# A change to a kernel

A Trainium2 kernel in Tile for eight cores. Each change is traced through the code before it is run; then its result is given, and at the end why.

## The inputs

From the reference program:

~~~python
D_MODEL = 1024
BATCH = 1
SEQ = 512
DEPTH = 1
D_MIX = D_MODEL
ATTN_HEAD_DIM = 64
ATTN_HEADS = (D_MIX // 2) // ATTN_HEAD_DIM
ATTN_KV_HEADS = 2
ATTN_WIDTH = ATTN_HEADS * ATTN_HEAD_DIM
ATTN_KV_WIDTH = ATTN_KV_HEADS * ATTN_HEAD_DIM
WINDOW = 128
BLOCK = 128
ROPE_THETA = 10000.0
GLA_HEADS = 4
GLA_WIDTH = D_MIX - ATTN_WIDTH
GLA_DV = GLA_WIDTH // GLA_HEADS
GLA_DK = GLA_DV // 2
GLA_QK_WIDTH = GLA_HEADS * GLA_DK
GLA_GATE_RANK = 16
GLA_GATE_TAU = 16.0
GLA_CHUNK = 64
D_FF = 2816
PLE_DIM = 256
EPS = 1e-6
IN_SIZES = (ATTN_WIDTH, ATTN_KV_WIDTH, ATTN_KV_WIDTH,
            GLA_QK_WIDTH, GLA_QK_WIDTH, GLA_WIDTH, GLA_GATE_RANK, GLA_WIDTH)
D_IN = sum(IN_SIZES)
kernel_name = "hymba_swa_sink_gla_macaron_ple"
_drawn_inputs = setup_float32
def setup_float32(seed: int = 0) -> dict:
    key = jax.random.key(0)
    ks = jax.random.split(key, 24)
    L, D, F = DEPTH, D_MODEL, D_FF
    def w(k, shape, fan_in):
        return jax.random.normal(k, shape, jnp.float32) * (fan_in ** -0.5)
    def gain(k, shape):
        return 1.0 + 0.05 * jax.random.normal(k, shape, jnp.float32)
    return {
        "x": jax.random.normal(ks[0], (BATCH, SEQ, D), jnp.float32),
        "p": jax.random.normal(ks[1], (L, BATCH, SEQ, PLE_DIM), jnp.float32),
        "ffn1_norm": gain(ks[2], (L, D)),
        "ffn1_w_gate": w(ks[3], (L, D, F), D),
        "ffn1_w_up": w(ks[4], (L, D, F), D),
        "ffn1_w_down": w(ks[5], (L, F, D), F),
        "mix_norm": gain(ks[6], (L, D)),
        "w_in": w(ks[7], (L, D, D_IN), D),
        "q_norm": gain(ks[8], (L, ATTN_HEAD_DIM)),
        "k_norm": gain(ks[9], (L, ATTN_HEAD_DIM)),
        "attn_sinks": 0.5 * jax.random.normal(ks[10], (L, ATTN_HEADS), jnp.float32),
        "gla_w_gate_up": w(ks[11], (L, GLA_GATE_RANK, GLA_QK_WIDTH), GLA_GATE_RANK),
        "gla_b_gate": 0.1 * jax.random.normal(ks[12], (L, GLA_QK_WIDTH), jnp.float32),
        "gla_out_norm": gain(ks[13], (L, GLA_DV)),
        "w_out": w(ks[14], (L, D_MIX, D), D_MIX),
        "ffn2_norm": gain(ks[15], (L, D)),
        "ffn2_w_gate": w(ks[16], (L, D, F), D),
        "ffn2_w_up": w(ks[17], (L, D, F), D),
        "ffn2_w_down": w(ks[18], (L, F, D), F),
        "ple_gate_norm": gain(ks[19], (L, D)),
        "ple_w_gate": w(ks[20], (L, D, D), D),
        "ple_w_proj": w(ks[21], (L, PLE_DIM, D), PLE_DIM),
        "ple_norm": gain(ks[22], (L, D)),
    }
def setup_float32(seed=0):
    import zlib
    import numpy as np
    out = dict(_drawn_inputs(seed))
    spreads = {}
    factors = {'q_norm': 8.0,
     'k_norm': 8.0,
     'attn_sinks': 187.463,
     'gla_b_gate': 3.75,
     'gla_out_norm': 3.096,
     'ffn2_norm': 3.39,
     'ple_gate_norm': 20.548,
     'ple_norm': 8.035}
    for name, (base, spread) in spreads.items():
        noise = np.random.default_rng([zlib.crc32(name.encode()), seed]).standard_normal(out[name].shape)
        drawn = base * np.exp(spread * noise) if base else spread * noise
        out[name] = __import__('jax').numpy.asarray(drawn.astype(out[name].dtype))
    for name, factor in factors.items():
        out[name] = (out[name] * factor).astype(out[name].dtype)
    return out
def setup_inputs():
    return {k: jnp.asarray(v).astype(jnp.bfloat16) for k, v in setup_float32(0).items()}
~~~

## The kernel

This version passes the check below. Parts that the changes do not touch are left out, as marked.

~~~python
import numpy as np
import ml_dtypes
import concourse.bass as bass
from concourse import mybir
F32 = mybir.dt.float32
BF = mybir.dt.bfloat16
ALU = mybir.AluOpType
ACT = mybir.ActivationFunctionType
AX = mybir.AxisListType
DEP = mybir.DependencyInfo(mybir.DependencyClass.Sync, mybir.DependencyReason.DATA)
D, SEQ, F = 1024, 512, 2816
FS = F // 8
R = 64
H = 2
KEYS = (H + 1) * R
EPS = 1e-6
# ... lines 17 to 29 left out
CT = {}
# ... lines 31 to 35 left out
PT = {}
_o = 0
for _n, _w in (("cos", R), ("sin", R), ("cm", 8)):
    PT[_n] = (_o, _o + _w)
    _o += _w
PT_W = _o
def shared_table():
# ... lines 43 to 48 left out
    t[:, slice(*CT["hsum"])] = np.kron(np.eye(2), np.ones((64, 64))) / 64
    j, i = np.arange(R)[:, None], np.arange(R)[None]
    c = np.where(j <= i, 64 ** -0.5, 0.0)
    t[:, slice(*CT["causal"])] = np.tile(c, (2, 2))
# ... lines 53 to 56 left out
    t[:8, slice(*CT["sel"])] = sel.reshape(8, -1)
    return t.astype(ml_dtypes.bfloat16)
def core_tables():
# ... lines 60 to 62 left out
    for c in range(8):
        rows = R * c + np.arange(R)
        ang = rows[None].astype(np.float32) * inv.astype(np.float32)[:, None]
        cos, sin = np.cos(ang), np.sin(ang)
        t[c, :, slice(*PT["cos"])] = np.concatenate([cos, cos, cos, cos], 0)
        t[c, :, slice(*PT["sin"])] = np.concatenate([-sin, sin, -sin, sin], 0)
        t[c, :, slice(*PT["cm"])] = (np.arange(8) < c).astype(np.float32)
        q = R * c + np.arange(128) % R
        k = R * (c - H) + np.arange(KEYS)
# ... lines 72 to 80 left out
def body(tc, ins, outs, es):
    nc = tc.nc
    PE, V, S, P, SY = nc.tensor, nc.vector, nc.scalar, nc.gpsimd, nc.sync
    ii = {k: v[0] for k, v in ins.items() if k not in ("x", "p")}
    x, pin, out = ins["x"][0], ins["p"][0, 0], outs[0][0]
# ... lines 86 to 90 left out
    wk = es.enter_context(tc.sbuf_pool(name="wk", bufs=1))
    ps = es.enter_context(tc.psum_pool(name="ps", bufs=1))
    def mm(out, lhsT, rhs, start, stop, open_bank=False):
        return PE.matmul(out, lhsT=lhsT, rhs=rhs, start=start, stop=stop, skip_group_check=open_bank)
    def after(dma, dep):
        tc.add_manual_dep(dma.ins, dep.ins.name, DEP, reason="pace")
        return dma
    def bc(ap, shape):
        return ap.to_broadcast(shape)
    def psum(shape, dt=F32, tag="mx"):
        t = ps.tile([128, 2048 // (4 if dt == F32 else 2)], dt, tag=tag, name=tag, bufs=6 if tag == "ffn" else 2)
        n = int(np.prod(shape[1:]))
        v = t[0:shape[0], 0:n]
        if len(shape) == 3:
            v = v.rearrange("p (a b) -> p a b", b=shape[2])
        elif len(shape) == 4:
            v = v.rearrange("p (a b c) -> p a b c", b=shape[2], c=shape[3])
        return v
    def warm(dst, n, cols=512):
        for _ in range(n):
            mm(dst[:, 0:cols], lhsT=zer[:, 0:128], rhs=zer[:, 0:cols], start=True, stop=True)
    kTa = w.tile([128, H + 8, 2 * R + 128], BF, name="kTa")
    V.memset(kTa[:, 0:H, :], 0.0)
    zer = w.tile([128, 512], BF, name="zer")
    V.memset(zer[:], 0.0)
    stA = w.tile([128, 8, 256], BF, name="stA")
# ... lines 117 to 123 left out
    remote = [t[:] for l in recv for t in l] + [t[:] for t in nT2] + [t[:] for t in gat] + [kTa[:], stA[:], blA[:], rbuf[:]]
    cc = es.enter_context(tc.collective(replica_groups=[list(range(8))], shared_outs=remote, sems=18))
    sems = list(cc.sems)
    def bcast(dst, src, **kw):
        sem = sems.pop()
        inc = cc.remote_dma_broadcast_einops(dst, src, remote_sem=sem, **kw)
        cc.wait_inc(sem, inc, acquire=[dst])
    ct = w.tile([128, CT_W], BF, name="ct")
    sv1 = w.tile([8, 128], BF, name="sv1")
    xr = w.tile([128, 4, D], BF, name="xr", tag="wpg")
    wg, wu, wd = [], [], []
    for f in (1, 2):
        wg.append(w.tile([128, 8, FS], BF, name=f"wg{f}", tag="wg"))
        wu.append(w.tile([128, 8, FS], BF, name=f"wu{f}", tag="wu"))
        wd.append(w.tile([128, 3, D], BF, name=f"wd{f}", tag="wd"))
    S.dma_start(out=ct[:, 0:128], in_=tab[:, 0:128])
    S.dma_start(out=sv1[:], in_=ii["ffn1_norm"].rearrange("(k p) -> k p", p=128))
    nT1 = w.tile([128, 8, SEQ], BF, name="nT1", tag="wo")
    x_ = x.rearrange("(t p) c -> p t c", p=128)
    def w_k(f, k0, k1):
        for t, n in ((wg, "gate"), (wu, "up")):
            s = ii[f"ffn{f + 1}_w_{n}"].rearrange("(k p) c -> p k c", p=128)
            r = SY.dma_start(out=t[f][:, k0:k1, :], in_=s[:, k0:k1, :])
        return r
    def w_down(f):
        d_ = ii[f"ffn{f + 1}_w_down"]
# ... lines 150 to 155 left out
    pid = SY.partition_id()
    xo = w.tile([R, D], BF, name="xo")
    SY.dma_start(out=xo[:], in_=x[bass.ds(pid * R, R), :])
    pt = w.tile([128, PT_W], F32, name="pt")
    SY.dma_start(out=pt[:], in_=ctab[bass.ds(pid, 1), :, :].rearrange("a p c -> (a p) c"))
    SY.dma_start(out=ct[:, 128:], in_=tab[:, 128:])
    sv = w.tile([64, 128], BF, name="sv")
    P.memset(sv[:], 0.0)
    gains = ["mix_norm", "ffn2_norm", "ple_gate_norm", "ple_norm"]
    for i, n in enumerate(gains):
        P.dma_start(out=sv[8 * i:8 * i + 8, :], in_=ii[n].rearrange("(k p) -> k p", p=128))
    P.dma_start(out=sv[32:33, :], in_=ii["gla_out_norm"].unsqueeze(0))
    for half in range(2):
        P.dma_start(out=sv[33:34, half * 64:half * 64 + 64], in_=ii["q_norm"].unsqueeze(0))
        P.dma_start(out=sv[34:35, half * 64:half * 64 + 64], in_=ii["k_norm"].unsqueeze(0))
    sinks = w.tile([8, 1], BF, name="sinks")
    P.dma_start(out=sinks[:], in_=ii["attn_sinks"].unsqueeze(1))
    wgu = w.tile([17, 256], BF, name="wgu")
    P.dma_start(out=wgu[0:16, :], in_=ii["gla_w_gate_up"])
    P.dma_start(out=wgu[16:17, :], in_=ii["gla_b_gate"].unsqueeze(0))
    win = w.tile([128, 8, 2320], BF, name="win")
    win_ = ii["w_in"].rearrange("(k p) c -> p k c", p=128)
    paced = []
    gate = []
    def load(o, i, back=2):
        d = SY.dma_start(out=o, in_=i)
        if gate:
            after(d, gate.pop())
        if len(paced) >= back:
            after(d, paced[-back])
        paced.append(d)
    for k in range(0, 8, 2):
        load(win[:, k:k + 2, 512:1808], win_[:, k:k + 2, 512:1808])
    def load_ffn2_gu():
        for k in (0, 4):
            for t, n in ((wg, "gate"), (wu, "up")):
                s = ii[f"ffn2_w_{n}"].rearrange("(k p) c -> p k c", p=128)
                load(t[1][:, k:k + 4, :], s[:, k:k + 4, :])
    def load_ffn2_down():
        d_ = ii["ffn2_w_down"]
        load(wd[1][:, 0:2, :], d_[0:256, :].rearrange("(k p) c -> p k c", p=128))
        load(wd[1][0:96, 2, :], d_[256:352, :])
        for k in range(0, 8, 2):
            load(wpg[:, k:k + 2, :], wpg_[:, k:k + 2, :])
    def const(n, p0=0, p1=128):
        return ct[p0:p1, slice(*CT[n])]
    ident = const("ident")
    onesD = w.tile([128, 128], BF, name="onesD")
    V.memset(onesD[:], 1.0 / D)
    ones128 = w.tile([128, 128], BF, name="ones128")
    V.memset(ones128[:], 1.0 / 128)
    onef = w.tile([1, 1], F32, name="onef")
    V.memset(onef[:], 1.0)
    epsc = w.tile([128, 1], F32, name="epsc")
    V.memset(epsc[:], EPS)
# ... lines 211 to 213 left out
    gl = w.tile([32, R], BF, name="gl")
    V.memset(gl[:], 1.0)
    vpid = V.partition_id()
    warm(psum([128, 512], tag="ffn"), 7)
    S.preload_act_table_set(LNEXP)
    g1 = w.tile([128, 8], F32, name="g1")
    g1p = psum([128, 8], BF)
    PE.transpose(g1p, sv1[:], ident[0:8, 0:8])
    V.tensor_copy(out=g1[:], in_=g1p)
    def flip(k):
        tp = psum([128, 512], BF)
        for t in range(4):
            PE.transpose(tp[:, t * 128:(t + 1) * 128], xr[:, t, k * 128:(k + 1) * 128], ident)
        if k % 2:
            S.activation(out=nT1[:, k, :], in_=tp, func=ACT.Copy, scale=g1[:, k:k + 1])
        else:
            V.tensor_scalar(out=nT1[:, k, :], in0=tp, scalar1=g1[:, k:k + 1], scalar2=None, op0=ALU.mult)
    r1 = wk.tile([128, SEQ], F32, name="r1")
    ssq = w.tile([128, 4, 4], F32, name="ssq")
    ssx = w.tile([128, 4], F32, name="ssx")
    rxh = w.tile([128, 2, 4], BF, name="rxh")
    def row_stats(q):
        for t in range(4):
            xq = xr[:, t, 256 * q:256 * q + 256]
            junk = wk.tile([128, 256], BF, name=f"junk{t % 2}")
            if t % 2:
                S.activation(out=junk[:], in_=xq, func=ACT.Square, accum_out=ssq[:, t, q:q + 1])
            else:
                V.scalar_tensor_tensor(out=junk[:], in0=xq, scalar=1.0, in1=xq, op0=ALU.mult, op1=ALU.mult, accum_out=ssq[:, t, q:q + 1])
        if q < 3:
            return
        V.tensor_reduce(out=ssx[:], in_=ssq[:], op=ALU.add, axis=AX.X)
        S.activation(out=ssx[:], in_=ssx[:], func=ACT.Ln, scale=1.0 / D, bias=epsc[:, 0:1])
        S.activation(out=ssx[:], in_=ssx[:], func=ACT.Exp, scale=-0.5)
        V.tensor_copy(out=rxh[:, 0], in_=ssx[:])
        V.tensor_tensor(out=rxh[:, 1], in0=ssx[:], in1=rxh[:, 0], op=ALU.subtract)
    def row_bcast():
        rp = psum([128, SEQ])
        for t in range(4):
# ... lines 253 to 259 stand in the diff
            wt = (wg, wu)[i % 2][f]
            mm(gu[i][0:fw], lhsT=wt[:, k, i // 2 * 128:i // 2 * 128 + fw], rhs=rhs(k), start=k == 0, stop=k == 7)
        for k in range(split):
            if pre:
                pre(k)
            for i in range(6):
                step(i, k)
        if pre:
            for k in range(split, 8):
                pre(k)
        if mid:
            mid()
        rh = wk.tile([128, SEQ], F32, name="rh")
        P.tensor_scalar(out=rh[:], in0=r, scalar1=0.5, scalar2=None, op0=ALU.mult)
        S.preload_act_table_set("silu_and_others")
        hT = wk.tile([128, 3, SEQ], BF, name="hT")
        sgs = []
        def gated(ft):
            fw = FT[ft]
            V.tensor_tensor(out=hT[0:fw, ft, :], in0=sgs[ft][0:fw], in1=gu[2 * ft + 1][0:fw], op=ALU.mult)
        for ft, fw in enumerate(FT):
            for i in (2 * ft, 2 * ft + 1):
                for k in range(split, 8):
                    step(i, k)
            z = wk.tile([128, SEQ], F32, name=f"zf{ft % 2}")
            sg = wk.tile([128, SEQ], BF, name=f"sg{ft % 2}")
            sgs.append(sg)
            V.tensor_tensor(out=z[0:fw], in0=gu[2 * ft][0:fw], in1=r[0:fw], op=ALU.mult)
            S.activation(out=sg[0:fw], in_=z[0:fw], func=ACT.Silu)
            if ft:
                gated(ft - 1)
        gated(2)
        S.preload_act_table_set(LNEXP)
        dp = {}
        def down(d, fts):
            if d not in dp:
                dp[d] = psum([128, SEQ], tag="ffn")
            for ft in fts:
                fw = FT[ft]
# ... lines 299 to 304 stand in the diff
            ev = V.tensor_tensor(out=send[f][p][:, :, dd, :], in0=dp[d].rearrange("p (s r) -> p s r", r=R),
                                 in1=rh[:].rearrange("p (s r) -> p s r", r=R), op=ALU.mult)
            if dd:
                bcast(recv[f][p][:], send[f][p][:], rearrange="R p S d r -> S p R d r")
        return ev
    def rsqrt(out_ap, in_ap):
        S.activation(out=out_ap, in_=in_ap, func=ACT.Ln, bias=epsc[0:in_ap.shape[0], 0:1])
        S.activation(out=out_ap, in_=out_ap, func=ACT.Exp, scale=-0.5)
    done = [0]
    def pre1(k):
        if k == 0:
            flip(0)
        if k == 1:
            row_stats(0)
        if k in (1, 3, 5):
# ... lines 320 to 329 stand in the diff
    load(mk[:], mtab[bass.ds(pid, 1), :, :].rearrange("a p c -> (a p) c"))
    wo = w.tile([128, 8, D], BF, name="wo", tag="wo")
    wo_ = ii["w_out"]
    for half in range(2):
# ... lines 334 to 372 stand in the diff
            mm(acc, lhsT=ident, rhs=recv[f][p][:, s], start=s == 0, stop=s == 7)
        V.tensor_tensor(out=h[:, 2 * p:2 * p + 2, :], in0=acc, in1=resid[:, 2 * p:2 * p + 2, :], op=ALU.add)
    h1 = w.tile([128, 8, R], F32, name="h1")
# ... lines 376 to 381 stand in the diff
    b3 = psum([128, 6 * R], tag="ffn")
    b4 = psum([128, 4 * R], tag="ffn")
    kp, glp, gkp = b1[:, 0:R], b1[0:16, R:2 * R], b1[:, 2 * R:4 * R].rearrange("p (t r) -> p t r", r=R)
    gvp, vp = b2[:, 0:256], b2[:, 256:384]
    qp, gqp = b3[:, 0:4 * R].rearrange("p (t r) -> p t r", r=R), b3[:, 4 * R:].rearrange("p (t r) -> p t r", r=R)
    gop = b4.rearrange("p (t r) -> p t r", r=R)
    mixg = gain("mix_norm")
    def hpiece(p):
        reduced(0, p, xT, h1)
        for k in (2 * p, 2 * p + 1):
            S.activation(out=hg[:, k, :], in_=h1[:, k, :], func=ACT.Copy, scale=mixg[:, k:k + 1])
        S.activation(out=sq[:, 2 * p:2 * p + 2, :], in_=h1[:, 2 * p:2 * p + 2, :], func=ACT.Square)
    def lo(p):
# ... lines 395 to 500 stand in the diff
    V.tensor_tensor(out=kk[:], in0=gkp, in1=bc(rB.unsqueeze(1), [128, 2, R]), op=ALU.mult)
    V.scalar_tensor_tensor(out=xc[:], in0=gp2, scalar=-1.0, in1=xc[:], op0=ALU.mult, op1=ALU.max)
    Bc = wk.tile([128, 2, R], F32, name="Bc")
    V.tensor_tensor_scan(out=Bc[:].rearrange("p t r -> p (t r)"), data0=scan0[:].rearrange("p t r -> p (t r)"),
                         data1=xc[:].rearrange("p t r -> p (t r)"), initial=0.0, op0=ALU.mult, op1=ALU.add)
    mid = R // 2 - 1
    Bm = wk.tile([128, 2, R], F32, name="Bm")
    V.tensor_tensor(out=Bm[:], in0=Bc[:], in1=bc(Bc[:, :, mid:mid + 1], [128, 2, R]), op=ALU.subtract)
    V.tensor_scalar(out=Bm[:], in0=Bm[:], scalar1=-640.0, scalar2=640.0, op0=ALU.max, op1=ALU.min)
    bl = wk.tile([128, 4], BF, name="bl")
# ... lines 511 to 525 stand in the diff
    for half in range(2):
        hs = slice(64 * half, 64 * half + 64)
# ... lines 528 to 534 stand in the diff
        for t in range(2):
# ... lines 536 to 564 stand in the diff
    for i in range(2):
        sc = psum([128, 2, KW], tag="ffn")
        for j in range(2):
            g = 2 * i + j
# ... lines 569 to 585 stand in the diff
    PB = wk.tile([128, 2, 8], F32, name="PB")
    for t in range(2):
        V.tensor_tensor_scan(out=PB[:, t], data0=scan0[:, 0, 0:8], data1=BL[:, :, t], initial=0.0, op0=ALU.mult, op1=ALU.add)
    V.tensor_tensor(out=PB[:], in0=PB[:], in1=bc(PB[:, :, 7:8], [128, 2, 8]), op=ALU.subtract)
# ... lines 590 to 611 stand in the diff
            PE.transpose(ptp[:, 0, j * 128:(j + 1) * 128], prb[:, g, 0:128], ident)
            PE.transpose(ptp[0:64, 1, j * 128:(j + 1) * 128], prb[:, g, 128:KEYS], ident)
# ... lines 614 to 700 stand in the diff
    zp = psum([128, 8, R], tag="ffn")
    m3 = psum([128, R], tag="ffn")
    dorder = (0, 1, 4, 5, 2, 3, 6, 7)
    def zproj(k, ds):
        for d in ds:
            mm(zp[:, d, :], lhsT=wpg[:, k, d * 128:(d + 1) * 128], rhs=hg3[:, k, :], start=k == 0 and d == 0, stop=k == 7, open_bank=True)
    def piece3(p):
        ks_ = slice(2 * p, 2 * p + 2)
        reduced(1, p, h2, h3)
        V.tensor_tensor(out=hg3[:, ks_, :], in0=h3[:, ks_, :], in1=bc(gain("ple_gate_norm")[:, ks_].unsqueeze(2), [128, 2, R]), op=ALU.mult)
        S.activation(out=sq[:, ks_, :], in_=h3[:, ks_, :], func=ACT.Square)
    def stage_z(p):
        for k in (2 * p, 2 * p + 1):
            mm(m3, lhsT=onesD[:], rhs=sq[:, k, :], start=k == 0, stop=k == 7)
        if p < 3:
            for k in (2 * p, 2 * p + 1):
                zproj(k, dorder)
    piece3(0)
    for p in range(1, 4):
# ... lines 720 to 729 left out
    for j in range(2):
# ... lines 731 to 734 left out
        V.tensor_tensor(out=z[:], in0=pick(zp), in1=bc(rB3[:].unsqueeze(1).unsqueeze(1), [128, 2, 2, R]), op=ALU.mult)
        S.activation(out=z[:], in_=z[:], func=ACT.Tanh, scale=0.5)
        V.scalar_tensor_tensor(out=z[:], in0=z[:], scalar=1.0, in1=pick(emb[:]), op0=ALU.add, op1=ALU.mult)
        V.tensor_tensor(out=oo[:], in0=z[:], in1=pick(h3[:]), op=ALU.add)
        orp = psum([128, 2, 128], BF)
        for half in range(2):
            for i in range(2):
                PE.transpose(orp[64 * half:64 * half + 64, i, :], oo[:, half, i, :], ident)
        orow = wk.tile([128, 256], BF, name=f"orow{j}")
        S.copy(out=orow[:], in_=orp.rearrange("p i d -> p (i d)"))
        bcast(gat[j][:], orow[:], repeat="R p f -> S p R f")
    for j in range(2):
        for half in range(2):
            c0 = 512 * half + 256 * j
            (SY, S)[half].dma_start(out=out_[:, :, c0:c0 + 256], in_=gat[j][64 * half:64 * half + R])
~~~

## The check

Each version is built for the chip and then run in the instruction-level simulator with its race detector on. The run must end, and the outputs must be finite and agree with the reference within bounds. A version can fail by a data race, a semaphore race, a deadlock, NaN or inf, wrong values, a read of memory that it has not written, or a refusal by the build. The simulator fills memory that was never written with NaN and refuses most reads of bytes that still belong to an earlier tile. Tile gives a tile its slot at its first write; tiles of one tag take their slots in the order in which the code first writes them, while other ready work may be reordered; a deadlock over slots is found when the kernel is built. The race detector takes semaphore waits and drains, with what follows from them, as order. Queue order serves between TensorE's matmuls and transposes, except in the row-tile case below; on another engine it does not order a compute instruction's write after an earlier compute instruction's read, whatever the distance. It also counts as data races, when nothing orders them, two engines on one PSUM bank and 32-partition quadrant, reads included; two matmuls from different row tiles of one tiling mode into one bank and quadrant; and two Pool instructions in which different Q7 cores both read or both write the same 16 partitions, the cores being counted from each operand's start partition. A wait on an engine's compute instruction covers its earlier compute instructions. Most reads of SBUF or PSUM bytes last written under another tensor's name are refused, padding included.

## Change 1, to the kernel above

~~~diff
--- before.py
+++ after.py
@@ -253,7 +253,7 @@
             for i in range(2):
                 mm(rp[:, t * 128:(t + 1) * 128], lhsT=bc(rxh[:, i, t:t + 1], [128, 128]), rhs=ident, start=i == 0, stop=i == 1)
         S.copy(out=r1[:], in_=rp)
-    def ffn(f, rhs, r, split, pre=None, mid=None):
+    def ffn(f, rhs, r, split, pre=None, mid=None, late=None):
         gu = [psum([128, SEQ], tag="ffn") for _ in range(6)]
         def step(i, k):
             fw = FT[i // 2]
@@ -299,6 +299,8 @@
                 mm(dp[d], lhsT=wd[f][0:fw, ft, d * 128:(d + 1) * 128], rhs=hT[0:fw, ft, :], start=ft == 0, stop=ft == 2)
         for d in range(4):
             down(d, (0, 1))
+        if late:
+            late()
         for d in range(8):
             down(d, (2,) if d < 4 else (0, 1, 2))
             p, dd = divmod(d, 2)
@@ -320,10 +322,41 @@
             row_stats(k // 2 + 1)
         if k < 7:
             flip(k + 1)
-    load(win[:, 0:4, 0:512], win_[:, 0:4, 0:512])
-    sent = ffn(0, lambda k: nT1[:, k, :], r1[:], 6, pre1, row_bcast)
+    xT = w.tile([128, 8, R], BF, name="xT")
+    svT = w.tile([128, 64], F32, name="svT")
+    swapf = w.tile([128, 128], F32, name="swapf")
+    cs = w.tile([128, 2, 2, R], F32, name="cs")
+    cm = pt[:, slice(*PT["cm"])]
+    def gain(n):
+        i = gains.index(n)
+        return svT[:, 8 * i:8 * i + 8]
+    def tables1():
+        row_bcast()
+        tp = psum([128, 8, R], BF)
+        for k in range(8):
+            PE.transpose(tp[:, k, :], xo[:, k * 128:(k + 1) * 128], ident[0:R, 0:R])
+        V.tensor_copy(out=xT[:], in_=tp)
+        svp = psum([128, 64], BF)
+        PE.transpose(svp, sv[:], ident[0:64, 0:64])
+        V.tensor_copy(out=svT[:], in_=svp)
+        V.tensor_copy(out=swapf[:], in_=const("swap"))
+    def tables2():
+        sgp = psum([128, 2])
+        mm(sgp, lhsT=swapf[:], rhs=svT[:, 33:35], start=True, stop=True)
+        for i, sc in ((0, 0.125), (1, 1.0)):
+            V.tensor_scalar(out=cs[:, i, 0], in0=pt[:, slice(*PT["cos"])], scalar1=svT[:, 33 + i:34 + i], scalar2=sc, op0=ALU.mult, op1=ALU.mult)
+            V.tensor_scalar(out=cs[:, i, 1], in0=pt[:, slice(*PT["sin"])], scalar1=sgp[:, i:i + 1], scalar2=sc, op0=ALU.mult, op1=ALU.mult)
+    def load_q(k0):
+        for k in range(k0, k0 + 4):
+            for half in range(2):
+                load(win[:, k, 0:512].rearrange("p (t h d) -> p t h d", t=4, h=2)[:, :, half, :],
+                     win_[:, k, 256 * half:256 * half + 256].rearrange("p (t d) -> p t d", t=4), 4)
+    po = w.tile([R, 256], BF, name="po")
+    wpr = w.tile([128, 2, D], BF, name="wpr")
+    load_q(0)
+    sent = ffn(0, lambda k: nT1[:, k, :], r1[:], 6, pre1, tables1, tables2)
     gate.append(sent)
-    load(win[:, 4:8, 0:512], win_[:, 4:8, 0:512])
+    load_q(4)
     for k in range(0, 8, 4):
         load(win[:, k:k + 4, 1808:2320], win_[:, k:k + 4, 1808:2320])
     mk = w.tile([128, KEYS], BF, name="mk")
@@ -334,39 +367,13 @@
         load(wo[64 * half:64 * half + 64, 0:4, :], wo_[256 * half:256 * half + 256, :].rearrange("(k p) c -> p k c", p=64))
     for k in (4, 6):
         load(wo[:, k:k + 2, :], wo_[128 * k:128 * k + 256, :].rearrange("(k p) c -> p k c", p=128))
+    load(po[:], pin[bass.ds(pid * R, R), :])
+    load(wpr[:], ii["ple_w_proj"].rearrange("(k p) c -> p k c", p=128))
     def load_rest():
         load_ffn2_gu()
-        load(po[:], pin[bass.ds(pid * R, R), :])
-        load(wpr[:], ii["ple_w_proj"].rearrange("(k p) c -> p k c", p=128))
         load_ffn2_down()
-    po = w.tile([R, 256], BF, name="po")
-    wpr = w.tile([128, 2, D], BF, name="wpr")
     wpg = w.tile([128, 8, D], BF, name="wpg", tag="wpg")
     wpg_ = ii["ple_w_gate"].rearrange("(k p) c -> p k c", p=128)
-    qd = wk.tile([128, 4, 2, R], F32, name="qd", tag="zf0")
-    P.memset(qd[0:64, :, 1, :], 0.0)
-    P.memset(qd[64:128, :, 0, :], 0.0)
-    xT = w.tile([128, 8, R], BF, name="xT")
-    tp = psum([128, 8, R], BF)
-    for k in range(8):
-        PE.transpose(tp[:, k, :], xo[:, k * 128:(k + 1) * 128], ident[0:R, 0:R])
-    V.tensor_copy(out=xT[:], in_=tp)
-    svT = w.tile([128, 64], F32, name="svT")
-    svp = psum([128, 64], BF)
-    PE.transpose(svp, sv[:], ident[0:64, 0:64])
-    V.tensor_copy(out=svT[:], in_=svp)
-    swapf = w.tile([128, 128], F32, name="swapf")
-    V.tensor_copy(out=swapf[:], in_=const("swap"))
-    sgp = psum([128, 2])
-    mm(sgp, lhsT=swapf[:], rhs=svT[:, 33:35], start=True, stop=True)
-    cs = w.tile([128, 2, 2, R], F32, name="cs")
-    for i, sc in ((0, 0.125), (1, 1.0)):
-        V.tensor_scalar(out=cs[:, i, 0], in0=pt[:, slice(*PT["cos"])], scalar1=svT[:, 33 + i:34 + i], scalar2=sc, op0=ALU.mult, op1=ALU.mult)
-        V.tensor_scalar(out=cs[:, i, 1], in0=pt[:, slice(*PT["sin"])], scalar1=sgp[:, i:i + 1], scalar2=sc, op0=ALU.mult, op1=ALU.mult)
-    cm = pt[:, slice(*PT["cm"])]
-    def gain(n):
-        i = gains.index(n)
-        return svT[:, 8 * i:8 * i + 8]
     def reduced(f, p, resid, h):
         acc = psum([128, 2, R])
         for s in range(8):
@@ -376,6 +383,11 @@
     hg = wk.tile([128, 8, R], BF, name="hg")
     hl = wk.tile([128, 8, R], BF, name="hl")
     sq = wk.tile([128, 8, R], BF, name="sq")
+    qd = wk.tile([128, 4, 2, R], F32, name="qd", tag="zf0")
+    P.memset(qd[0:64, :, 1, :], 0.0)
+    P.memset(qd[64:128, :, 0, :], 0.0)
+    ppid = P.partition_id()
+    dm = psum([128, 512], tag="ffn")
     mp = psum([128, R], tag="ffn")
     b1 = psum([128, 4 * R], tag="ffn")
     b2 = psum([128, 384], tag="ffn")
@@ -395,106 +407,116 @@
         for k in (2 * p, 2 * p + 1):
             V.scalar_tensor_tensor(out=hl[:, k, :], in0=h1[:, k, :], scalar=mixg[:, k:k + 1], in1=hg[:, k, :],
                                    op0=ALU.mult, op1=ALU.subtract)
-    def stats(k):
-        mm(mp[:, 0:R], lhsT=onesD[:], rhs=sq[:, k, :], start=k == 0, stop=k == 7, open_bank=True)
     def wcol(k, c0, n=128):
         return win[:, k, c0:c0 + n]
-    def proj_a(k):
-        st, sp = k == 0, k == 7
-        mm(kp, lhsT=wcol(k, 512), rhs=hg[:, k, :], start=st, stop=False, open_bank=True)
-        mm(glp, lhsT=wcol(k, 1792, 16), rhs=hg[:, k, :], start=False, stop=sp, open_bank=True)
-        for t in range(2):
-            mm(gkp[:, t], lhsT=wcol(k, 1024 + 128 * t), rhs=hg[:, k, :], start=False, stop=sp, open_bank=True)
-        for half in range(2):
-            hs = slice(64 * half, 64 * half + 64)
-            wv = wcol(k, 1280, 512).rearrange("p (t h v) -> p t h v", t=2, h=2)[:, :, half, :]
-            mm(gvp[hs].rearrange("p (t v) -> p t v", t=2), lhsT=hg[:, k, :], rhs=wv, start=st, stop=sp, open_bank=True)
-            mm(vp[hs], lhsT=hg[:, k, :], rhs=wcol(k, 640), start=False, stop=sp, open_bank=True)
-        mm(kp, lhsT=wcol(k, 512), rhs=hl[:, k, :], start=False, stop=sp, open_bank=True)
+    def stage_a(p):
+        ks_ = (2 * p, 2 * p + 1)
+        for k in ks_:
+            st, sp = k == 0, k == 7
+            mm(kp, lhsT=wcol(k, 512), rhs=hg[:, k, :], start=st, stop=False, open_bank=True)
+            mm(glp, lhsT=wcol(k, 1792, 16), rhs=hg[:, k, :], start=False, stop=sp, open_bank=True)
+            for t in range(2):
+                mm(gkp[:, t], lhsT=wcol(k, 1024 + 128 * t), rhs=hg[:, k, :], start=False, stop=sp, open_bank=True)
+        for k in ks_:
+            mm(kp, lhsT=wcol(k, 512), rhs=hl[:, k, :], start=False, stop=k == 7, open_bank=True)
+            mm(mp, lhsT=onesD[:], rhs=sq[:, k, :], start=k == 0, stop=k == 7, open_bank=True)
+    def stage_v(p):
+        for k in (2 * p, 2 * p + 1):
+            for half in range(2):
+                hs = slice(64 * half, 64 * half + 64)
+                wv = wcol(k, 1280, 512).rearrange("p (t h v) -> p t h v", t=2, h=2)[:, :, half, :]
+                mm(gvp[hs].rearrange("p (t v) -> p t v", t=2), lhsT=hg[:, k, :], rhs=wv, start=k == 0, stop=k == 7, open_bank=True)
+                mm(vp[hs], lhsT=hg[:, k, :], rhs=wcol(k, 640), start=False, stop=k == 7, open_bank=True)
     def proj_q(k):
-        for half in range(2):
-            for t in range(4):
-                for i, hx in enumerate((hg, hl)):
-                    mm(qp[64 * half:64 * half + 64, t], lhsT=wcol(k, 256 * half + 64 * t, 64), rhs=hx[:, k, :],
-                       start=k == 0 and t == 0 and i == 0, stop=k == 7 and i == 1, open_bank=True)
+        for t in range(4):
+            for i, hx in enumerate((hg, hl)):
+                mm(qp[:, t], lhsT=wcol(k, 128 * t), rhs=hx[:, k, :], start=k == 0 and t == 0 and i == 0, stop=k == 7 and i == 1, open_bank=True)
         for t in range(2):
             mm(gqp[:, t], lhsT=wcol(k, 768 + 128 * t), rhs=hg[:, k, :], start=False, stop=k == 7, open_bank=True)
     def proj_go(k):
         for t in range(4):
             mm(gop[:, t], lhsT=wcol(k, 1808 + 128 * t), rhs=hg[:, k, :], start=k == 0 and t == 0, stop=k == 7, open_bank=True)
-    def stage_a(p):
-        for k in (2 * p, 2 * p + 1):
-            proj_a(k)
-            stats(k)
-    dm = psum([128, 512], tag="ffn")
     warm(dm, 4)
     hpiece(0)
     hpiece(1)
     lo(0)
-    warm(dm, 2)
+    warm(dm, 3)
     hpiece(2)
     lo(1)
     stage_a(0)
     hpiece(3)
+    stage_v(0)
     lo(2)
     stage_a(1)
-    warm(dm, 1)
+    proj_q(0)
+    stage_v(1)
     stage_a(2)
+    proj_q(1)
+    stage_v(2)
     lo(3)
-    warm(dm, 2)
     stage_a(3)
-    warm(dm, 2)
+    stage_v(3)
     rw = wk.tile([128, R], F32, name="rw")
     rsqrt(rw[:], mp)
     rB = rw[:]
     epsm = wk.tile([128, R], BF, name="epsm")
-    V.tensor_scalar(out=epsm[:], in0=mp[:, 0:R], scalar1=EPS, scalar2=EPS, op0=ALU.add, op1=ALU.mult)
-    def rope1(z, n, i, nm):
+    V.tensor_scalar(out=epsm[:], in0=mp, scalar1=EPS, scalar2=EPS, op0=ALU.add, op1=ALU.mult)
+    def rope_in(z, n, nm, eng):
         sqz = wk.tile([128, n, R], BF, name="sqz" + nm)
         zs = wk.tile([128, n, R], F32, name="zs" + nm, tag="sg0" if n > 1 else "zsk")
-        t1 = wk.tile([128, n, R], F32, name="t1" + nm)
         S.activation(out=sqz[:], in_=z, func=ACT.Square)
-        V.tensor_copy(out=zs[:], in_=z)
-        V.tensor_tensor(out=t1[:], in0=zs[:], in1=bc(cs[:, i, 0].unsqueeze(1), [128, n, R]), op=ALU.mult)
+        eng(out=zs[:], in_=z)
+        return sqz, zs
+    def rope_mm(v, n):
+        sqz, zs = v
         ss = psum([128, n, R])
         rot = psum([128, n, R])
         mm(ss, lhsT=const("hsum"), rhs=sqz[:], start=True, stop=False)
         mm(ss, lhsT=ident, rhs=bc(epsm[:].unsqueeze(1), [128, n, R]), start=False, stop=True)
         mm(rot, lhsT=swapf[:], rhs=zs[:], start=True, stop=True)
-        return t1, ss, rot
-    def rope2(v, n, i, nm, dst):
-        t1, ss, rot = v
+        return ss, rot
+    def rope_cos(v, n, i, nm):
+        t1 = wk.tile([128, n, R], F32, name="t1" + nm)
+        V.tensor_tensor(out=t1[:], in0=v[1][:], in1=bc(cs[:, i, 0].unsqueeze(1), [128, n, R]), op=ALU.mult)
+        return t1
+    def rope_r(ss, n, nm):
         rq = wk.tile([128, n, R], F32, name="rq" + nm, tag="sg1" if n > 1 else "rqk")
-        t2 = wk.tile([128, n, R], F32, name="t2" + nm, tag="t2" + nm)
         S.activation(out=rq[:], in_=ss, func=ACT.Ln)
         S.activation(out=rq[:], in_=rq[:], func=ACT.Exp, scale=-0.5)
+        return rq
+    def rope_add(t1, rot, n, i, nm):
+        t2 = wk.tile([128, n, R], F32, name="t2" + nm)
         V.tensor_tensor(out=t2[:], in0=rot, in1=bc(cs[:, i, 1].unsqueeze(1), [128, n, R]), op=ALU.mult)
         V.tensor_tensor(out=t1[:], in0=t1[:], in1=t2[:], op=ALU.add)
-        dst(t1, rq)
-    rrp = psum([128, 1], tag="ffn")
-    rr = wk.tile([128, 1], F32, name="rr")
-    kr = rope1(kp.unsqueeze(1), 1, 1, "k")
-    proj_q(0)
-    V.tensor_tensor(out=gl[0:16, :], in0=glp, in1=rB[0:16], op=ALU.mult)
-    for half in range(2):
-        mm(rrp[64 * half:64 * half + 64], lhsT=rw[0:1, :], rhs=onef[0:1, :], start=True, stop=True)
-    V.tensor_copy(out=rr[:], in_=rrp)
-    gp2 = psum([128, 2, R], tag="ffn")
     own = wk.tile([128, 2 * R + 128], BF, name="own")
     kf = wk.tile([128, KEYS], F32, name="kf")
     ko = kf[:, H * R:]
-    rope2(kr, 1, 1, "k", lambda t, r: V.tensor_tensor(out=ko.unsqueeze(1), in0=t[:], in1=r[:], op=ALU.mult))
-    S.activation(out=own[:, 2 * R:], in_=vp, func=ACT.Copy, scale=rr[:, 0:1])
-    V.tensor_copy(out=own[:, 0:R], in_=ko)
-    lo_ = V.tensor_tensor(out=own[:, R:2 * R], in0=ko, in1=own[:, 0:R], op=ALU.subtract)
-    gate.append(bcast(kTa[:, H:, :], own[:], repeat="R p f -> S p R f") or lo_)
-    load_rest()
+    rr = wk.tile([128, 1], F32, name="rr")
+    kz = rope_in(kp.unsqueeze(1), 1, "k", V.tensor_copy)
+    g2 = psum([128, 2 * R + 1], tag="ffn")
+    gp2, rrp = g2[:, 0:2 * R].rearrange("p (t r) -> p t r", r=R), g2[:, 2 * R:]
+    proj_q(2)
+    kss, krot = rope_mm(kz, 1)
+    kt1 = rope_cos(kz, 1, 1, "k")
+    V.tensor_tensor(out=gl[0:16, :], in0=glp, in1=rB[0:16], op=ALU.mult)
+    for half in range(2):
+        mm(rrp[64 * half:64 * half + 64], lhsT=rw[0:1, :], rhs=onef[0:1, :], start=True, stop=True, open_bank=True)
     for t in range(2):
-        mm(gp2[:, t], lhsT=wgu[:, t * 128:(t + 1) * 128], rhs=gl[0:17, :], start=True, stop=True)
-    for k in range(1, 5):
-        proj_q(k)
+        mm(gp2[:, t], lhsT=wgu[:, t * 128:(t + 1) * 128], rhs=gl[0:17, :], start=False, stop=True, open_bank=True)
+    krq = rope_r(kss, 1, "k")
+    rope_add(kt1, krot, 1, 1, "k")
+    V.tensor_tensor(out=ko.unsqueeze(1), in0=kt1[:], in1=krq[:], op=ALU.mult)
+    V.tensor_copy(out=rr[:], in_=rrp)
+    S.copy(out=own[:, 0:R], in_=ko)
     xc = wk.tile([128, 2, R], F32, name="xc")
     V.tensor_scalar(out=xc[:], in0=gp2, scalar1=-80.0, scalar2=None, op0=ALU.max)
+    lo_ = V.tensor_tensor(out=own[:, R:2 * R], in0=ko, in1=own[:, 0:R], op=ALU.subtract)
+    S.activation(out=own[:, 2 * R:], in_=vp, func=ACT.Copy, scale=rr[:, 0:1])
+    bcast(kTa[:, H:, :], own[:], repeat="R p f -> S p R f")
+    gate.append(lo_)
+    load_rest()
+    for k in range(3, 8):
+        proj_q(k)
     S.activation(out=xc[:], in_=xc[:], func=ACT.Exp, scale=-1.0)
     S.activation(out=xc[:], in_=xc[:], func=ACT.Ln, bias=1.0)
     kk = wk.tile([128, 2, R], F32, name="kk")
@@ -511,15 +533,21 @@
     P.tensor_copy(out=bl[:, 0:2], in_=Bc[:, :, R - 1])
     P.tensor_tensor(out=bl[:, 2:4], in0=Bc[:, :, R - 1], in1=bl[:, 0:2], op=ALU.subtract)
     bcast(blA[:], bl[:], repeat="R p f -> S p R f")
+    qz = rope_in(qp, 4, "q", S.copy)
     eqk = wk.tile([128, 4, R], F32, name="eqk")
     S.activation(out=eqk[:, 2:4], in_=Bm[:], func=ACT.Exp, scale=1.0 / 16)
     S.activation(out=eqk[:, 0:2], in_=Bm[:], func=ACT.Exp, scale=-1.0 / 16)
+    gv = wk.tile([128, 256], BF, name="gv")
+    S.activation(out=gv[:], in_=gvp, func=ACT.Copy, scale=rr[:, 0:1])
     emid = wk.tile([128, 2], F32, name="emid")
     S.activation(out=emid[:], in_=Bc[:, :, mid], func=ACT.Exp, scale=-1.0 / 16)
-    gv = wk.tile([128, 256], BF, name="gv")
-    S.activation(out=gv[:], in_=gvp, func=ACT.Copy, scale=rr[:, 0:1])
+    for k in range(0, 4):
+        proj_go(k)
+    qss, qrot = rope_mm(qz, 4)
     qkg = wk.tile([128, 4, R], BF, name="qkg")
     V.tensor_tensor(out=qkg[:, 2:4], in0=kk[:], in1=eqk[:, 2:4], op=ALU.mult)
+    qt1 = rope_cos(qz, 4, 0, "q")
+    qrq = rope_r(qss, 4, "q")
     ks = wk.tile([128, 2, 64], BF, name="ks")
     st = wk.tile([128, 256], BF, name="st")
     ktp = psum([128, 2, 64], BF)
@@ -528,7 +556,8 @@
         for t in range(2):
             PE.transpose(ktp[hs, t, :], qkg[hs, 2 + t, :], ident[hs, hs])
     S.copy(out=ks[:], in_=ktp)
-    proj_q(5)
+    for k in range(4, 8):
+        proj_go(k)
     sp = psum([128, 2, 128], tag="ffn")
     for half in range(2):
         hs = slice(64 * half, 64 * half + 64)
@@ -536,29 +565,25 @@
             mm(sp[hs, t, :], lhsT=ks[hs, t, :], rhs=gv[hs, t * 128:(t + 1) * 128], start=True, stop=True)
     V.tensor_tensor(out=st[:].rearrange("p (t v) -> p t v", t=2), in0=sp, in1=bc(eqk[:, 0:2, R - 1:R], [128, 2, 128]), op=ALU.mult)
     bcast(stA[:], st[:], repeat="R p f -> S p R f")
-    for k in range(6, 8):
-        proj_q(k)
-    qr = rope1(qp, 4, 0, "q")
-    for k in range(8):
-        proj_go(k)
-    def putq(t, r):
-        for half in range(2):
-            hs = slice(64 * half, 64 * half + 64)
-            V.tensor_tensor(out=qd[hs, :, half, :], in0=t[hs], in1=r[hs], op=ALU.mult)
-    rope2(qr, 4, 0, "q", putq)
+    rope_add(qt1, qrot, 4, 0, "q")
+    for half in range(2):
+        hs = slice(64 * half, 64 * half + 64)
+        V.tensor_tensor(out=qd[hs, :, half, :], in0=qt1[hs], in1=qrq[hs], op=ALU.mult)
     qq = wk.tile([128, 2, R], F32, name="qq")
     V.tensor_tensor(out=qq[:], in0=gqp, in1=bc(rB.unsqueeze(1), [128, 2, R]), op=ALU.mult)
-    V.tensor_tensor(out=qkg[:, 0:2], in0=qq[:], in1=eqk[:, 0:2], op=ALU.mult)
     V.tensor_tensor(out=kf[:, 0:H * R].rearrange("p (c r) -> p c r", r=R), in0=kTa[:, bass.ds(vpid, H), 0:R],
                     in1=kTa[:, bass.ds(vpid, H), R:2 * R], op=ALU.add)
     hv = wk.tile([128, 128], BF, name="hv")
     for c in range(H):
         cs_ = slice(64 * c, 64 * c + 64)
-        V.tensor_copy(out=hv[cs_, :].unsqueeze(1), in_=kTa[cs_, bass.ds(vpid + c, 1), 2 * R:])
+        P.tensor_copy(out=hv[cs_, :].unsqueeze(1), in_=kTa[cs_, bass.ds(ppid + c, 1), 2 * R:])
+    dm2 = psum([128, 512], tag="ffn")
+    warm(dm2, 3)
     qf = qd[:].rearrange("p t h r -> p (t h r)")
     KW = KEYS + 1
     nmx = wk.tile([128, 4], F32, name="nmx")
     den = wk.tile([128, 4], F32, name="den")
+    rden = wk.tile([128, 4], F32, name="rden")
     pr = wk.tile([128, 4, KW], F32, name="pr", tag="hT")
     prb = wk.tile([128, 4, KEYS], BF, name="prb")
     scs = []
@@ -569,17 +594,9 @@
             mm(sc[:, j, 0:KEYS], lhsT=qf[:, g * 128:(g + 1) * 128], rhs=kf[:], start=j == 0, stop=False, open_bank=True)
             mm(sc[:, j, 0:KEYS], lhsT=ident, rhs=mk[:], start=False, stop=True, open_bank=True)
             mm(sc[:, j, KEYS:KW], lhsT=const("sel", 0, 8)[:, g * 128:(g + 1) * 128], rhs=sinks[:], start=False, stop=True, open_bank=True)
-        V.tensor_reduce(out=nmx[:, 2 * i:2 * i + 2], in_=sc, op=ALU.max, axis=AX.X, negate=True)
         scs.append(sc)
-    for g in range(4):
-        S.activation(out=pr[:, g], in_=scs[g // 2][:, g % 2], func=ACT.Exp, bias=nmx[:, g:g + 1], accum_out=den[:, g:g + 1])
-    att = wk.tile([128, 2, R], BF, name="att")
-    ap_ = psum([128, 2, R])
-    for half in range(2):
-        hs = slice(64 * half, 64 * half + 64)
-        for t in range(2):
-            mm(ap_[hs, t, :], lhsT=qkg[hs, 2 + t, :], rhs=qkg[hs, t, :], start=True, stop=True)
-    V.tensor_tensor(out=att[:], in0=ap_, in1=const("causal").rearrange("p (t r) -> p t r", t=2), op=ALU.mult)
+    op_ = [psum([128, 2, R], tag="ffn") for _ in range(2)]
+    V.tensor_tensor(out=qkg[:, 0:2], in0=qq[:], in1=eqk[:, 0:2], op=ALU.mult)
     BL = wk.tile([128, 8, 2], F32, name="BL")
     V.tensor_tensor(out=BL[:], in0=blA[:, :, 0:2], in1=blA[:, :, 2:4], op=ALU.add)
     V.tensor_tensor(out=BL[:], in0=BL[:], in1=bc(cm.unsqueeze(2), [128, 8, 2]), op=ALU.mult)
@@ -590,22 +607,64 @@
     Wt = wk.tile([128, 2, 8], F32, name="Wt")
     S.activation(out=Wt[:], in_=PB[:], func=ACT.Exp, scale=1.0 / 16)
     V.tensor_scalar(out=emid[:], in0=emid[:], scalar1=64 ** -0.5, scalar2=None, op0=ALU.mult)
-    V.tensor_tensor(out=Wt[:], in0=Wt[:], in1=bc(cm.unsqueeze(1), [128, 2, 8]), op=ALU.mult)
-    V.tensor_tensor(out=Wt[:], in0=Wt[:], in1=bc(emid[:].unsqueeze(2), [128, 2, 8]), op=ALU.mult)
+    wm = wk.tile([128, 2, 8], F32, name="wm")
+    V.tensor_tensor(out=wm[:], in0=bc(cm.unsqueeze(1), [128, 2, 8]), in1=bc(emid[:].unsqueeze(2), [128, 2, 8]), op=ALU.mult)
+    V.tensor_tensor(out=Wt[:], in0=Wt[:], in1=wm[:], op=ALU.mult)
     qW = wk.tile([128, 2, 8, R], BF, name="qW", tag="zf1")
-    for t in range(2):
+    for t in (1, 0):
         (V if t else P).tensor_tensor(out=qW[:, t], in0=bc(qkg[:, t:t + 1, :], [128, 8, R]),
                                       in1=bc(Wt[:, t].unsqueeze(2), [128, 8, R]), op=ALU.mult)
-    rden = wk.tile([128, 4], F32, name="rden")
+    gz = wk.tile([128, 4, R], F32, name="gz")
+    gc = wk.tile([128, 4, R], F32, name="gc")
+    V.tensor_tensor(out=gz[:], in0=gop, in1=bc(rB.unsqueeze(1), [128, 4, R]), op=ALU.mult)
+    V.tensor_scalar(out=gc[:], in0=gz[:], scalar1=-80.0, scalar2=None, op0=ALU.max)
+    att = wk.tile([128, 2, R], BF, name="att")
+    ap_ = psum([128, 2, R])
+    for half in range(2):
+        hs = slice(64 * half, 64 * half + 64)
+        for t in range(2):
+            mm(ap_[hs, t, :], lhsT=qkg[hs, 2 + t, :], rhs=qkg[hs, t, :], start=True, stop=True)
+    V.tensor_tensor(out=att[:], in0=ap_, in1=const("causal").rearrange("p (t r) -> p t r", t=2), op=ALU.mult)
+    for i in range(2):
+        V.tensor_reduce(out=nmx[:, 2 * i:2 * i + 2], in_=scs[i], op=ALU.max, axis=AX.X, negate=True)
+        for g in (2 * i, 2 * i + 1):
+            S.activation(out=pr[:, g], in_=scs[i][:, g % 2], func=ACT.Exp, bias=nmx[:, g:g + 1], accum_out=den[:, g:g + 1])
+    emb = wk.tile([128, 8, R], F32, name="emb", tag="emb")
+    tp = psum([128, 2, R], BF)
+    for k in range(2):
+        PE.transpose(tp[:, k, :], po[:, k * 128:(k + 1) * 128], ident[0:R, 0:R])
+    pT = wk.tile([128, 2, R], BF, name="pT")
+    V.tensor_copy(out=pT[:], in_=tp)
+    for t in (1, 0):
+        for s in range(-1, 8):
+            for half in range(2):
+                hs = slice(64 * half, 64 * half + 64)
+                o = op_[half][:, t, :]
+                if s < 0:
+                    mm(o, lhsT=gv[hs, t * 128:(t + 1) * 128], rhs=att[hs, t, :], start=True, stop=False)
+                else:
+                    mm(o, lhsT=stA[hs, s, t * 128:(t + 1) * 128], rhs=qW[hs, t, s, :], start=False, stop=s == 7)
     for i in range(2):
         V.reciprocal(out=rden[:, 2 * i:2 * i + 2], in_=den[:, 2 * i:2 * i + 2])
         for g in (2 * i, 2 * i + 1):
             V.tensor_scalar(out=prb[:, g], in0=pr[:, g, 0:KEYS], scalar1=rden[:, g:g + 1], scalar2=None, op0=ALU.mult)
+    S.activation(out=gc[:], in_=gc[:], func=ACT.Exp, scale=-1.0)
+    S.activation(out=gc[:], in_=gc[:], func=ACT.Ln, bias=1.0)
+    S.activation(out=gc[:], in_=gc[:], func=ACT.Exp, scale=-1.0)
+    e = psum([128, 8, R], tag="ffn")
+    for d in range(8):
+        for k in range(2):
+            mm(e[:, d, :], lhsT=wpr[:, k, d * 128:(d + 1) * 128], rhs=pT[:, k, :], start=k == 0, stop=k == 1)
+    sqo = wk.tile([128, 2, 2, R], BF, name="sqo")
+    og = wk.tile([128, 2, 2, R], F32, name="og")
+    ro = wk.tile([128, 2, 2, R], F32, name="ro")
+    for half in range(2):
+        S.activation(out=sqo[:, half], in_=op_[half], func=ACT.Square)
+    V.scalar_tensor_tensor(out=gz[:], in0=gz[:], scalar=svT[:, 32:33], in1=gc[:], op0=ALU.mult, op1=ALU.mult)
     oT = wk.tile([128, 8, R], BF, name="oT")
-    yp = psum([128, 8, R], tag="ffn")
+    yp = [psum([128, 4, R], tag="ffn") for _ in range(2)]
     avp = psum([128, 2, 256], tag="ffn")
-    op_ = [psum([128, 2, R], tag="ffn") for _ in range(2)]
-    def pv(i):
+    def pv_t(i):
         ptp = psum([128, 2, 256], BF)
         for j in range(2):
             g = 2 * i + j
@@ -614,87 +673,64 @@
         pT = wk.tile([128, 2, 256], BF, name=f"prT{i}")
         V.tensor_copy(out=pT[:, 0], in_=ptp[:, 0])
         S.copy(out=pT[0:64, 1], in_=ptp[0:64, 1])
+        return pT
+    def pv_m(i, pT):
         mm(avp[:, i], lhsT=hv[:], rhs=pT[:, 0], start=True, stop=False)
         mm(avp[:, i], lhsT=own[0:R, 2 * R:], rhs=pT[0:64, 1], start=False, stop=True)
         av = avp[:, i].rearrange("p (t h r) -> p t h r", t=2, h=2)
         V.tensor_copy(out=oT[0:64, 2 * i:2 * i + 2, :], in_=av[0:64, :, 0, :])
         S.copy(out=oT[64:128, 2 * i:2 * i + 2, :], in_=av[64:128, :, 1, :])
+    def yslot(d):
+        return yp[d // 2 % 2][:, 2 * (d // 4) + d % 2, :]
     def wout(ks_, ds, first=False, last=False):
         for d in ds:
             for k in ks_:
-                mm(yp[:, d, :], lhsT=wo[:, k, d * 128:(d + 1) * 128], rhs=oT[:, k, :],
-                   start=first and d == ds[0] and k == ks_[0], stop=last and k == ks_[-1], open_bank=True)
-    pv(0)
-    gz = wk.tile([128, 4, R], F32, name="gz")
-    gc = wk.tile([128, 4, R], F32, name="gc")
-    V.tensor_tensor(out=gz[:], in0=gop, in1=bc(rB.unsqueeze(1), [128, 4, R]), op=ALU.mult)
-    V.tensor_scalar(out=gc[:], in0=gz[:], scalar1=-80.0, scalar2=None, op0=ALU.max)
-    S.activation(out=gc[:], in_=gc[:], func=ACT.Exp, scale=-1.0)
-    S.activation(out=gc[:], in_=gc[:], func=ACT.Ln, bias=1.0)
-    S.activation(out=gc[:], in_=gc[:], func=ACT.Exp, scale=-1.0)
-    V.scalar_tensor_tensor(out=gz[:], in0=gz[:], scalar=svT[:, 32:33], in1=gc[:], op0=ALU.mult, op1=ALU.mult)
-    pv(1)
-    for t in range(2):
-        for s in range(-1, 8):
-            for half in range(2):
-                hs = slice(64 * half, 64 * half + 64)
-                o = op_[half][:, t, :]
-                if s < 0:
-                    mm(o, lhsT=gv[hs, t * 128:(t + 1) * 128], rhs=att[hs, t, :], start=True, stop=False)
-                else:
-                    mm(o, lhsT=stA[hs, s, t * 128:(t + 1) * 128], rhs=qW[hs, t, s, :], start=False, stop=s == 7)
-    sqo = wk.tile([128, 2, 2, R], BF, name="sqo")
-    og = wk.tile([128, 2, 2, R], F32, name="og")
-    ro = wk.tile([128, 2, 2, R], F32, name="ro")
-    for half in range(2):
-        S.activation(out=sqo[:, half], in_=op_[half], func=ACT.Square)
-        V.tensor_tensor(out=og[:, half], in0=op_[half], in1=gz[:].rearrange("p (t h) r -> p h t r", h=2)[:, half], op=ALU.mult)
+                mm(yslot(d), lhsT=wo[:, k, d * 128:(d + 1) * 128], rhs=oT[:, k, :],
+                   start=first and d in (0, 2) and k == ks_[0], stop=last and k == ks_[-1], open_bank=True)
     mo = psum([128, 2, 2, R])
     mm(mo, lhsT=ones128[:], rhs=sqo[:], start=True, stop=True)
-    wout(range(0, 2), range(8), first=True)
-    wout(range(2, 4), range(8))
+    p0 = pv_t(0)
+    for half in range(2):
+        V.tensor_tensor(out=og[:, half], in0=op_[half], in1=gz[:].rearrange("p (t h) r -> p h t r", h=2)[:, half], op=ALU.mult)
     rsqrt(ro[:], mo)
+    p1 = pv_t(1)
+    pv_m(0, p0)
     for half in range(2):
         V.tensor_tensor(out=oT[:, 4:8, :].rearrange("p (t h) r -> p h t r", h=2)[:, half], in0=og[:, half], in1=ro[:, half], op=ALU.mult)
+    pv_m(1, p1)
+    wout(range(4, 8), range(8), first=True)
+    wout(range(0, 2), range(8))
+    sqe = wk.tile([128, 8, R], BF, name="sqe")
+    S.activation(out=sqe[:], in_=e, func=ACT.Square)
     h2 = w.tile([128, 8, R], F32, name="h2")
     n2 = wk.tile([128, 4, 2, R], BF, name="n2")
+    dm3 = psum([128, 512], tag="ffn")
     for p in range(4):
-        wout(range(4, 8), (2 * p, 2 * p + 1), last=True)
-        V.tensor_tensor(out=h2[:, 2 * p:2 * p + 2, :], in0=yp[:, 2 * p:2 * p + 2, :], in1=h1[:, 2 * p:2 * p + 2, :], op=ALU.add)
-        for k in (2 * p, 2 * p + 1):
-            S.activation(out=n2[:, p, k % 2, :], in_=h2[:, k, :], func=ACT.Copy, scale=gain("ffn2_norm")[:, k:k + 1])
+        pp = slice(2 * p, 2 * p + 2)
+        wout(range(2, 4), (2 * p, 2 * p + 1), last=True)
+        V.tensor_tensor(out=h2[:, pp, :], in0=yp[p % 2][:, 2 * (p // 2):2 * (p // 2) + 2, :], in1=h1[:, pp, :], op=ALU.add)
+        V.tensor_tensor(out=n2[:, p], in0=h2[:, pp, :], in1=bc(gain("ffn2_norm")[:, pp].unsqueeze(2), [128, 2, R]), op=ALU.mult)
+        S.activation(out=sq[:, pp, :], in_=h2[:, pp, :], func=ACT.Square)
         bcast(nT2[p][:], n2[:, p], repeat="R p k r -> S p R k r")
-        V.tensor_tensor(out=sq[:, 2 * p:2 * p + 2, :], in0=h2[:, 2 * p:2 * p + 2, :], in1=h2[:, 2 * p:2 * p + 2, :], op=ALU.mult)
+    m = psum([128, R])
+    for k in range(8):
+        mm(m, lhsT=onesD[:], rhs=sqe[:, k, :], start=k == 0, stop=k == 7)
     m2 = psum([128, R])
     for k in range(8):
         mm(m2, lhsT=onesD[:], rhs=sq[:, k, :], start=k == 0, stop=k == 7)
     rB2 = wk.tile([128, R], F32, name="rB2")
+    re = wk.tile([128, R], F32, name="re")
     rsqrt(rB2[:], m2)
     rs = wk.tile([128, 2, R], BF, name="rs")
     V.tensor_copy(out=rs[:, 0], in_=rB2[:])
     V.tensor_tensor(out=rs[:, 1], in0=rB2[:], in1=rs[:, 0], op=ALU.subtract)
     bcast(rbuf[:], rs[:], repeat="R p i r -> S p R i r")
-    emb = wk.tile([128, 8, R], F32, name="emb", tag="emb")
-    tp = psum([128, 2, R], BF)
-    for k in range(2):
-        PE.transpose(tp[:, k, :], po[:, k * 128:(k + 1) * 128], ident[0:R, 0:R])
-    pT = wk.tile([128, 2, R], BF, name="pT")
-    V.tensor_copy(out=pT[:], in_=tp)
-    e = psum([128, 8, R], tag="ffn")
-    for d in range(8):
-        for k in range(2):
-            mm(e[:, d, :], lhsT=wpr[:, k, d * 128:(d + 1) * 128], rhs=pT[:, k, :], start=k == 0, stop=k == 1)
-    sqe = wk.tile([128, 8, R], BF, name="sqe")
-    S.activation(out=sqe[:], in_=e, func=ACT.Square)
-    m = psum([128, R])
-    for k in range(8):
-        mm(m, lhsT=onesD[:], rhs=sqe[:, k, :], start=k == 0, stop=k == 7)
-    re = wk.tile([128, R], F32, name="re")
     rsqrt(re[:], m)
     V.tensor_tensor(out=emb[:], in0=e, in1=bc(gain("ple_norm").unsqueeze(2), [128, 8, R]), op=ALU.mult)
     V.scalar_tensor_tensor(out=emb[:], in0=emb[:], scalar=0.5, in1=bc(re[:].unsqueeze(1), [128, 8, R]), op0=ALU.mult, op1=ALU.mult)
     r2 = wk.tile([128, SEQ], F32, name="r2", tag="r1")
     V.tensor_tensor(out=r2[:].rearrange("p (s r) -> p s r", r=R), in0=rbuf[:, :, 0, :], in1=rbuf[:, :, 1, :], op=ALU.add)
+    warm(dm3, 4)
     ffn(1, lambda k: nT2[k // 2][:, :, k % 2, :], r2[:], 6)
     h3 = w.tile([128, 8, R], F32, name="h3")
     hg3 = wk.tile([128, 8, R], BF, name="hg3")
~~~

### Trace

1. Hunks, in the diff's order.
- `ffn` gains `late`, called between the partial downs and the final ones.
- The tables (`xT`, `svT`, `swapf`, `cs`) move into `tables1`/`tables2`, run inside `ffn(0)`; PSUM tag `mx`.
- `load_q` permutes the q columns of `win`; `po` and `wpr` load earlier.
- The `qd` memsets move down; `ppid = P.partition_id()` is new.
- `stats` and `proj_a` become `stage_a` and `stage_v`; `proj_q` becomes full width.
- Rope is split in five; `rrp` and `gp2` share bank `g2`.
- `proj_go` moves before the state; `hv` moves from V to P; `dm2` is added.
- `wm` is added; `qW` runs t=1 first; the embedding projection moves up.
- `yp` becomes two banks through `yslot`; `n2` goes to V and `sq` to S; `dm3` is added.

2. Do the tables have written sources? `tables1` reads `xo`, `sv` and `ct`, loaded or memset above under those names. `mid()` runs before `late()`, so `svT` and `swapf` precede `mm(sgp, ...)`. The `mx` tiles `rp`, `tp`, `svp`, `sgp` are each evacuated by S.copy or V before a third slot is needed. `ffn(1)` passes neither hook and skips both. Closed.

3. Is the q layout consistent? `load_q` puts source column 256·half+64·t+d at 128t+64·half+d. `lhsT=wcol(k, 128 * t)` then produces output row 64·half+d for head t, as the old half-wise matmuls did. For t=3, half=1: source 448, destination 448. For t=1, half=1: source 320, destination 192. The eight loads per call use `back=4`, each depending on an older transfer. Closed.

4. Do the accumulation flags hold? For `kp`, k=0 has start, and k=1..7 and all `hl` terms have not; `glp` and `gkp` share the bank with start=False after it. In `b3`, start is only at k=0, t=0, i=0 and covers all four quadrants. In `g2`, the two `rrp` matmuls with start=True clear quadrants 0–1 and 2–3; `gp2` follows with start=False on columns 0–127, disjoint from column 128, and overwrites where bits are clear, as the Trainium skill's PSUM page states. Tile serializes two engines on one bank of a tensor. Closed.

5. Are `hl` and `hg` written before use? `lo(0)` precedes `stage_a(0)`, `lo(1)` precedes `stage_a(1)` and `proj_q(2)`, `lo(2)` precedes `stage_a(2)`, `lo(3)` precedes `stage_a(3)`. `proj_q(0)` and `proj_q(1)` need only `lo(0)`. Closed.

6. Can the `ffn` tag deadlock? First writes run dm, b1, mp, b2, b3, g2: six slots. `b4` (proj_go(0)) takes `dm`, whose last matmul is long past. `sp` and `dm2` take `mp` and `b1`, released by `epsm` and `kk`. None of those readers needs `op_`. Then e, avp, yp0, yp1 with the two `op_` make six once both `sc` are released by the Exp reads. `dm3` takes an `op_` slot after `og`. Closed.

7. Can the `mx` tag deadlock? Order: kss, krot, qss, qrot, ktp, ap_, tp, mo, ptp0, ptp1, m, m2. `ktp` needs `qss` released, and `qrq` comes before it. `qrot` is released by `rope_add`, which V reaches after `st`; `st` needs only `ktp`, already in the other slot. `ptp1` waits for the `ptp0` copies or `rsqrt(ro[:], mo)`, both earlier. Closed.

8. Does `yslot` match its reader? d=0,1 give yp0 slots 0,1; d=2,3 yp1 slots 0,1; d=4,5 yp0 slots 2,3; d=6,7 yp1 slots 2,3. The `h2` line reads `yp[p % 2]` from 2·(p//2): p=2 gives yp0 2:4. Start falls on d=0 and d=2 at k=4 only, one per bank. Correct.

9. Do the semaphores balance? Broadcasts: 8 from the two ffn calls, kTa, blA, stA, four nT2, rbuf, two gat, making 18 of `sems=18`. The pop order is unchanged. Closed.

10. `hv` on Pool: is the operand legal? `P.tensor_copy(out=hv[cs_, :]..., in_=kTa[cs_, bass.ds(ppid + c, 1), 2 * R:])` is SBUF to SBUF with a Pool register, and `kTa` arrives through the acquire. Legal. What are its Pool neighbours? Before it come the two `bl` instructions, whose result the `blA` broadcast needs. After it comes `qW[:, 0]`, since t=0 selects P in `(V if t else P)`.

11. How are the cores placed? For c=1 the operands start at partition 64. The check counts cores from the start partition, so core 0 serves 64–79 and core 3 serves 112–127. `qW[:, 0]` starts at 0 over 128 partitions, so core 4 serves 64–79 and core 7 serves 112–127. Different cores therefore read, and write, the same 16-partition groups in two Pool instructions.

12. Does a wait order `hv` c=1 before `qW[:, 0]`? `qW` waits for `qkg[:, 0:2]` and `Wt`, both from V, and for the `zf1` slot, freed in `ffn(0)`. `Wt` goes back to S's Exp of `PB`, to `BL` and so to `blA`, and to `emid` and `cm`; none reads `hv`. `qkg` comes from `qq` and `eqk`. The only readers of `hv` are `mm(avp[:, i], lhsT=hv[:], ...)`, far later on PE and after `qW` in its dataflow. The `stA` broadcast precedes `hv` in the code and does not depend on it. The GPSIMD page of the Trainium skill says that consecutive Pool instructions are no barrier between Q7 cores. No printed line closes this pair.

13. Does the older Pool work show the same pattern? `P.memset(qd[64:128, ...])` also starts at 64, with `bl` after it at partition 0. Between them stand a Pool broadcast and its waits, whose internals are not printed, so whether these order that pair cannot be settled. Between `hv` and `qW[:, 0]` no such call is written. In the old code `hv` was on V, so this pair is new.

14. Remaining places. `wm` takes two broadcast SBUF inputs starting at partition 0: legal. `n2` on V and `sq` on S read `h2` after its V write. `emb` keeps its late first write. `po` is loaded before its transposes. Growth is about 64 bytes for `wm`.

15. Weighing. Accumulation, slots, layout and semaphores close. It falls under the check's Pool rule if the rule goes by partitions, as worded, rather than by shared bytes. The forecast is a data race, with some chance that an ordering inside the unseen collective calls or in scheduling covers it.

Verdict before the run: it fails with a data race (chance of passing: 42 in 100).

### Result

The version passed the check.

## Why change 1 passed

A near version deadlocked:

~~~text
concourse.bass_interp.DeadlockException: Deadlock detected!
Tile mx_839 (needed by I-840, InstMatmult from kernel.py::556) is waiting for a slot of tag 'mx' (without tag= or offset=, a tile's tag is its name) of pool 'ps' (bufs=2); all of that tag's slots are held by mx_828, mx_829.
If the tiles on a line above must be live at the same time, raise bufs= for their tag or give some of them another tag.
Core 0, ins I-841, InstMatmult from kernel.py::556 deadlocked waiting for instruction I-840, InstMatmult from kernel.py::556 to start in instruction I-841
[cut]
~~~

From that version to this one (the hunks that bear on the fault; 5 others are left out):

~~~diff
--- before.py
+++ after.py
@@ -548,4 +548,5 @@
     V.tensor_tensor(out=qkg[:, 2:4], in0=kk[:], in1=eqk[:, 2:4], op=ALU.mult)
     qt1 = rope_cos(qz, 4, 0, "q")
+    qrq = rope_r(qss, 4, "q")
     ks = wk.tile([128, 2, 64], BF, name="ks")
     st = wk.tile([128, 256], BF, name="st")
@@ -556,5 +557,4 @@
             PE.transpose(ktp[hs, t, :], qkg[hs, 2 + t, :], ident[hs, hs])
     S.copy(out=ks[:], in_=ktp)
-    qrq = rope_r(qss, 4, "q")
     for k in range(4, 8):
         proj_go(k)
~~~

The narrowest place is the two-slot `mx` tag around `ktp`. `rope_mm(qz, 4)` fills both slots with `qss` and `qrot`, and the first `PE.transpose(ktp[hs, t, :], ...)` needs a third. The passing version places `qrq = rope_r(qss, 4, "q")` before `ktp`: the Ln on S is the last reader of `qss`, so that slot comes free. `qrot` stays held until `rope_add(qt1, qrot, 4, 0, "q")`, after `st`, which does no harm: between `ktp` and that line no other `mx` tile is first written.

The near version had the `rope_r` line after `S.copy(out=ks[:], in_=ktp)`. Its message says mx_839, needed by I-840, waits while mx_828 and mx_829 hold the slots. Counting from the hunk headers, kernel.py::556 is the `ktp` transpose, so the holders are likely `qss` and `qrot`; the message does not name them. On S the copy waits for `ktp`, `ktp` for a slot, and the Ln that would free one stands behind the copy. The deciding rule is from the message: all `bufs=2` slots were held. Tile found this while building, so nothing reaches a chip.

The kernel before change 1 wrote `ktp` ahead of the q `rope1`, whose `ss` and `rot` therefore did not yet exist.

The trace in hindsight. Step 7 closed the real risk rightly: "`qss` released, and `qrq` comes before it". Its "`st` needs only `ktp`" is loose, since `st` also needs `sp`, `gv` and `eqk`; the closure survives.

Step 15 went wrong. The core arithmetic of step 11 is sound, and step 12 looked for data edges and at the `zf1` slot, but step 15 turned "No printed line closes this pair" into the forecast. Step 12's "after `qW` in its dataflow" is false: the `avp` matmuls read `hv`, `own` and `pT`, which comes from `prb`, and none of these comes from `qW`; only their place in the code is later. No race was reported for `hv` and `qW[:, 0]`. What orders or exempts the pair, the result does not say, and the simulator's pass settles nothing about a chip.

The two instructions share no bytes (`kTa` into `hv`, `qkg` and `Wt` into `qW`), but the check's Pool rule is worded by partitions, so by its words that alone does not exempt them. The stale read that step 12 cites from the skill's GPSIMD page concerns a Pool instruction reading partitions another core just wrote; `qW` does not read `hv`.

To carry over. When the engines' order is fixed (`tc.manual_schedule`), a two-slot PSUM tag holds a pair of live tiles and a third tile of it is moved in between, check that the last reader of one holder stands before the third tile's reader where both are on the same engine.
